# A change to a kernel

A Trainium2 kernel in Tile. Each change is traced through the code before it is run; then its result is given, and at the end why.

## The inputs

From the reference program:

~~~python
D_MODEL = 2048
BATCH = 1
SEQ = 256
DEPTH = 1
DEC_BATCH = 8
DEC_SEQ = 4
PAST_LEN = 2048
PAGE_SIZE = 128
D_CONV = D_MODEL // 2
CONV_A_WIDTH = 3
N_HEADS = 8
HEAD_DIM = 128
D_GDN = N_HEADS * HEAD_DIM
GDN_CONV_WIDTH = 4
CHUNK = 64
D_FF = 4 * D_MODEL
ALPHA = (2 * DEPTH) ** 0.25
BETA_INIT = (8 * DEPTH) ** -0.25
LN_EPS = 1e-5
NORM_EPS = 1e-6
SPLITS = (D_CONV, D_CONV, D_CONV, D_GDN, D_GDN, D_GDN, D_GDN, N_HEADS, N_HEADS, D_MODEL, D_MODEL)
D_PROJ = sum(SPLITS)
kernel_name = 'hybrid_shortconv_gdn_deepnorm_step'
_drawn_inputs = setup_inputs
def setup_inputs(seed: int = 0) -> dict:
    key = jax.random.key(seed)
    ks = jax.random.split(key, 24)
    f32 = jnp.float32
    nrm = lambda k, shape, s: jax.random.normal(k, shape, f32) * s
    col_scale = jnp.concatenate([
        jnp.ones((2 * D_CONV,), f32), jnp.full((D_CONV,), BETA_INIT, f32),
        jnp.ones((2 * D_GDN,), f32), jnp.full((D_GDN,), BETA_INIT, f32),
        jnp.ones((D_GDN + 2 * N_HEADS + 2 * D_MODEL,), f32)])
    dt = jnp.exp(jax.random.uniform(ks[5], (DEPTH, N_HEADS), f32, np.log(1e-3), np.log(1e-1)))
    return {
        'x_prompt': nrm(ks[0], (BATCH, SEQ, D_MODEL), 1.0),
        'x_sample': nrm(ks[1], (DEC_BATCH, DEC_SEQ, D_MODEL), 1.0),
        'state_conv_a': nrm(ks[2], (DEPTH, DEC_BATCH, CONV_A_WIDTH - 1, D_CONV), 1.0),
        'state_gdn_conv': nrm(ks[3], (DEPTH, DEC_BATCH, GDN_CONV_WIDTH - 1, 3 * D_GDN), 1.0),
        'state_gdn': nrm(ks[4], (DEPTH, DEC_BATCH, N_HEADS, HEAD_DIM, HEAD_DIM), 0.1),
        'w_in': nrm(ks[6], (DEPTH, D_MODEL, D_PROJ), D_MODEL ** -0.5) * col_scale,
        'conv_a_w': nrm(ks[7], (DEPTH, CONV_A_WIDTH, D_CONV), CONV_A_WIDTH ** -0.5),
        'gdn_conv_w': nrm(ks[8], (DEPTH, GDN_CONV_WIDTH, 3 * D_GDN), GDN_CONV_WIDTH ** -0.5),
        'a_log': jnp.log(jax.random.uniform(ks[9], (DEPTH, N_HEADS), f32, 1.0, 16.0)),
        'dt_bias': dt + jnp.log(-jnp.expm1(-dt)),
        'gdn_norm_w': 1.0 + nrm(ks[10], (DEPTH, HEAD_DIM), 0.02),
        'w_a_out': nrm(ks[11], (DEPTH, D_CONV, D_MODEL), BETA_INIT * D_CONV ** -0.5),
        'w_b_out': nrm(ks[12], (DEPTH, D_GDN, D_MODEL), BETA_INIT * D_GDN ** -0.5),
        'w_o': nrm(ks[13], (DEPTH, D_MODEL, D_MODEL), BETA_INIT * D_MODEL ** -0.5),
        'ln1_g': 1.0 + nrm(ks[14], (DEPTH, D_MODEL), 0.02),
        'ln1_b': nrm(ks[15], (DEPTH, D_MODEL), 0.02),
        'w_up': nrm(ks[16], (DEPTH, D_MODEL, D_FF), BETA_INIT * D_MODEL ** -0.5),
        'w_down': nrm(ks[17], (DEPTH, D_FF, D_MODEL), BETA_INIT * D_FF ** -0.5),
        'ln2_g': 1.0 + nrm(ks[18], (DEPTH, D_MODEL), 0.02),
        'ln2_b': nrm(ks[19], (DEPTH, D_MODEL), 0.02),
    }
def setup_inputs(seed=0):
    import zlib
    import numpy as np
    out = dict(_drawn_inputs(seed))
    spreads = {}
    factors = {'gdn_norm_w': 32.5, 'ln1_g': 7.372, 'ln1_b': 7.294, 'ln2_g': 8.091, 'ln2_b': 8.28}
    for name, (base, spread) in spreads.items():
        noise = np.random.default_rng([zlib.crc32(name.encode()), seed]).standard_normal(out[name].shape)
        drawn = base * np.exp(spread * noise) if base else spread * noise
        out[name] = __import__('jax').numpy.asarray(drawn.astype(out[name].dtype))
    for name, factor in factors.items():
        out[name] = (out[name] * factor).astype(out[name].dtype)
    return out
~~~

## The kernel

This version passes the check below. Parts that the changes do not touch are left out, as marked.

~~~python
from contextlib import ExitStack
import numpy as np
import concourse.bass as bass
import concourse.tile as tile
from concourse import mybir
from concourse._compat import with_exitstack
F32 = mybir.dt.float32
F32R = mybir.dt.float32r
I32 = mybir.dt.int32
AF = mybir.ActivationFunctionType
ALU = mybir.AluOpType
PSUM = bass.MemoryType.PSUM
P = 128
D = 2048
NP_ = 256
NS = 32
NT = NP_ + NS
NX = NT + 2
KT = D // P
H = 8
DFF = 8192
ALPHA = 2.0 ** 0.25
# ... lines 23 to 27 left out
GW = 256
KB = 4
AHEAD = 3
def _constants():
    k = np.arange(P)[:, None]
    m = np.arange(P)[None, :]
# ... lines 34 to 41 stand in the diff
    i = np.arange(64)[None, :]
    f["lc"] = (k % 64) <= i
    f["mbias"] = np.where((k % 64) <= i, 0.0, -1e30)
# ... lines 45 to 52 left out
    same = k // 4 == m // 4
# ... lines 54 to 81 left out
def hybrid_kernel(ctx: ExitStack, tc: tile.TileContext, A):
    nc = tc.nc
    ctx.enter_context(tc.manual_schedule())
    def pool(name, bufs=1, **kw):
        return ctx.enter_context(tc.tile_pool(name=name, bufs=bufs, **kw))
    cp = pool("cp")
    wp = pool("wp", 4)
# ... lines 89 to 93 left out
    def nm(s):
        counter[0] += 1
        return f"{s}{counter[0]}"
    def gtile():
        n = nm("g")
        return gp.tile([P, 512], F32, tag="g", name=n)
    def bc(ap, n):
        sh = list(ap.shape)
        return ap.unsqueeze(len(sh)).to_broadcast(sh + [n])
    def bmid(ap, n):
        sh = list(ap.shape)
        return ap.unsqueeze(1).to_broadcast([sh[0], n] + sh[1:])
    act, dve, pe, gps, sp = nc.scalar, nc.vector, nc.tensor, nc.gpsimd, nc.sync
    def tt(out, a, b, op):
        dve.tensor_tensor(out=out, in0=a, in1=b, op=op)
    def stt(out, a, s, b, o0, o1):
        dve.scalar_tensor_tensor(out=out, in0=a, scalar=s, in1=b, op0=o0, op1=o1)
    MUL, ADD, SUB, MIN, MAX = ALU.mult, ALU.add, ALU.subtract, ALU.min, ALU.max
    w_in = A["w_in"][0]
    blocks = []
    def add_group(W, col0, row0, nk, acts, evac, width=NT):
        gi = dict(W=W, col0=col0, acts=acts, evac=evac, width=width)
        for j in range(nk // KB):
# ... lines 117 to 122 stand in the diff
        if i >= len(blocks):
            return
        gi, r0, k0, _, _ = blocks[i]
        t = wp.tile([P, KB, GW], F32, tag="raw", name=nm("raw"))
# ... lines 127 to 141 stand in the diff
            gi["ps"] = acp.tile([P, 2, 512], F32, tag="acc", name=nm("acc"))
        ps = gi["ps"]
        h, l = his.pop(i), los.pop(i)
        ah, al = gi["acts"]()
        n = gi["width"]
        for k in range(KB):
            for t in range(2):
                o = ps[:, t, 0:n]
                wh = h[:, k, t * P:(t + 1) * P]
                wl = l[:, k, t * P:(t + 1) * P]
                xh_, xl_ = ah[:, k0 + k, 0:n], al[:, k0 + k, 0:n]
                st = first and k == 0
                en = last and k == KB - 1
# ... lines 155 to 160 stand in the diff
    cf = cp.tile([P, CF.shape[1]], F32, name="cf")
    ci = cp.tile([P, CI.shape[1]], I32, name="ci")
    def cst(n):
        a, b = CF_AT[n]
        return cf[:, a:b]
    def msk(n):
        a, b = CI_AT[n]
        return ci[:, a:b]
    ident = cst("ident")
    ones = cst("ones")
    xh = xp.tile([P, KT, NT], F32R, tag="XH", name="xh")
    xl = xp.tile([P, KT, NT], F32R, tag="XL", name="xl")
    ao = ap_.tile([P, 2, H, NT], F32, tag="ao", name="ao")
    a_f, o_f = ao[:, 0], ao[:, 1]
    hw = cp.tile([P, 24, 28], F32, name="hw")
    hwa = cp.tile([P, 8, 19], F32, name="hwa")
    lnp = cp.tile([P, 33], F32, name="lnp")
    wbar = cp.tile([P, KT, 16], F32, name="wbar")
    wba = cp.tile([P, KT, 32], F32R, name="wba")
    arow = cp.tile([P, 2, 8], F32, name="arow")
    epsc = cp.tile([P, 3], F32, name="epsc")
    stB = cp.tile([P, 24, 27], F32, name="stB")
    stA = cp.tile([P, 8, 18], F32, name="stA")
    gd = {}
    acts_x = lambda: (xh, xl)
# ... lines 186 to 197 stand in the diff
                act.copy(pad[:, 3:259], ps[:, t, 0:NP_])
                act.copy(sm[:, :, 3:7], ps[:, t, NP_:NT].rearrange("p (b s) -> p b s", s=4))
                c = cv[:, 0:312]
# ... lines 201 to 224 stand in the diff
        for sec, c0 in ((1, C_K), (0, C_Q), (2, C_V)):
            for p in range(2):
                add_group(w_in, c0 + 512 * G + GW * p, 0, KT, acts_x, conv_evac(sec, G, p))
        mark["kqv_end", G] = len(blocks)
    def h_evac(p):
        def f(ps):
            hs = gd["pool"].tile([P, 2, NT], F32, tag="hs", name=nm("hs"))
            act.copy(hs, ps[:, :, 0:NT])
            gd["hs"] = hs
        return [f]
# ... lines 235 to 242 stand in the diff
            tt(pc[:, :, 2:258], ps[:, :, 0:NP_], hs[:, :, 0:NP_], MUL)
            for t in range(2):
                sm = pc[:, t, 258:306].rearrange("p (b s) -> p b s", s=6)
# ... lines 246 to 248 left out
        def f2(ps):
            pc, cc = gd["pc"], gd["cc"]
            for t in range(2):
                ti = 2 * p + t
                c = cc[:, t, 0:304]
                dve.tensor_scalar(out=c, in0=pc[:, t, 0:304], scalar1=hwa[:, ti, 16:17], scalar2=None, op0=MUL)
                for j in range(1, 3):
                    stt(c, pc[:, t, j:j + 304], hwa[:, ti, 16 + j:17 + j], c, MUL, ADD)
                gps.tensor_copy(stA[:, ti, :].rearrange("p (g j) -> p g j", j=2),
                                pc[:, t, 256:310].rearrange("p (g s) -> p g s", s=6)[:, :, 0:2])
# ... lines 259 to 284 left out
    ph = {}
# ... lines 286 to 311 left out
    def wo_evac(p):
# ... lines 313 to 346 left out
        def sums(ps):
# ... lines 348 to 351 left out
            else:
                s2 = ph["pool"].tile([P, 2, NT], F32, tag="sg", name=nm("sq"), bufs=2)
# ... lines 354 to 356 left out
        def both(*fs):
            def f(ps):
                for g in fs:
                    g(ps)
            return f
        if p == 0:
# ... lines 363 to 369 stand in the diff
        for t, u in ((s1, da), (s2, qa)):
            pe.matmul(t[:, 0:NT], ones, u[:, 0, :], start=True, stop=False)
            pe.matmul(t[:, 0:NT], ones, u[:, 1, :], start=False, stop=True)
# ... lines 373 to 376 left out
        act.activation(va, va, AF.Sqrt, bias=epsc[:, 0:1])
        dve.reciprocal(out=av, in_=va)
        stt(nb, dm, -1.0, av, MUL, MUL)
# ... lines 380 to 385 stand in the diff
            t = ph["pool"].tile([P, 2, NT], F32, tag="yt", name=nm("x1"), bufs=2)
            tt(t, ph["dh"][:, q, 0:NT], ph["dl"][:, q, 0:NT], ADD)
            tt(t, t, bmid(av, 2), MUL)
# ... lines 389 to 399 stand in the diff
            if p == 0:
                ph["hh"] = xp.tile([P, KT, NT], F32R, tag="XH", name=nm("hh"))
                ph["hl"] = xp.tile([P, KT, NT], F32R, tag="XL", name=nm("hl"))
# ... lines 403 to 406 left out
            act.copy(w, ps[:, :, NT:NX])
            tt(q, ps[:, :, 0:NT], bmid(av, 2), MUL)
            for u in range(2):
# ... lines 410 to 418 stand in the diff
            tt(a, a, ps[:, :, 0:NT], ADD)
        if c == 3:
            return [f, lambda ps: out_tiles(p)]
        return [f]
    def out_tiles(p):
# ... lines 424 to 430 left out
        g1, g2 = gtile(), gtile()
# ... lines 432 to 464 left out
    for c in range(4):
        for p in range(8):
            add_group(A["w_up"][0], 2048 * c + GW * p, 0, KT, lambda: (ph["dh"], ph["dl"]), up_evac(c, p), NX)
        if c == 3:
            mark["down3"] = len(blocks)
        for p in range(8):
# ... lines 471 to 476 stand in the diff
    sp.dma_start(cf[:, 0:128], A["cf"][:, 0:128])
    for i in range(4):
        c = slice(512 * i, 512 * i + 512)
# ... lines 480 to 495 left out
    sp.dma_start(arow[:, 0, :], A["a_log"].to_broadcast([P, 8]))
    sp.dma_start(arow[:, 1, :], A["dt_bias"].to_broadcast([P, 8]))
# ... lines 498 to 512 stand in the diff
            for u in range(12):
                t = 12 * q + u
                pe.transpose(g[:, u * 28:u * 28 + 28], hwr[:, t * P:(t + 1) * P], ident[0:28, 0:28])
# ... lines 516 to 521 left out
        act.copy(lnp, g[:, 160:193])
        act.copy(wba[:, :, 0:16], wbar)
        tt(wba[:, :, 16:32], wbar, wba[:, :, 0:16], SUB)
# ... lines 525 to 540 stand in the diff
        u = cp.tile([P, 3, 8], F32, name="gu")
        e = cp.tile([P, 3, 8], F32, name="ge")
        w = cp.tile([P, 3, 8], F32, name="gw")
# ... lines 544 to 554 left out
        g2 = cp.tile([P, 2, 8, 2], F32, name="g2")
        tt(g2, bc(g[:, 0:2, :], 2), cst("hmask").unsqueeze(1).unsqueeze(1).to_broadcast([P, 2, 8, 2]), MUL)
        gm = cp.tile([P, 8, 8], F32, name="gm")
        tt(gm, bmid(g[:, 2, :], 8), bc(cst("bm3"), 8), MUL)
        yield
# ... lines 560 to 763 stand in the diff
        vns = T([P, P], "vns")
        act.mul(vns, pv_[:, 0:P], sc[:, 1:2])
        tt(vm, bmid(vns, 8), bc(cst("bmask"), P), MUL)
        yield
        po = gtile()
# ... lines 769 to 838 stand in the diff
        yield
        for hh in range(4):
# ... lines 841 to 850 left out
    def states():
        for q in range(6):
            pt = gtile()
# ... lines 854 to 861 left out
        for q in range(2):
            pt = gtile()
# ... lines 864 to 866 left out
            act.copy(st[0:18, 0:512], pt[0:18, :])
            c = slice(512 * q, 512 * q + 512)
            gps.dma_start(A["new_conv_a_prompt"][0, 0, :, c], st[0:2, 0:512])
# ... lines 870 to 907 stand in the diff
                for _ in sgen:
                    pass
# ... lines 910 to 915 stand in the diff
            gcm.__exit__(None, None, None)
            p3 = pool("p3")
            ph["pool"] = p3
# ... lines 919 to 928 left out
        if i == mark["down3"]:
            ph["gb"] = ph["pool"].tile([P, 2, D], F32, tag="R3", name="gb2")
# ... lines 931 to 938 stand in the diff
    final()
_INS = ['x_prompt', 'x_sample', 'state_conv_a', 'state_gdn_conv', 'state_gdn', 'w_in', 'conv_a_w', 'gdn_conv_w',
# ... lines 941 to 962 left out
~~~

## The check

Each version is built for the chip and then run in the instruction-level simulator with its race detector on. The run must end, and the outputs must be finite and agree with the reference within bounds. A version can fail by a data race, a semaphore race, a deadlock, NaN or inf, wrong values, a read of memory that it has not written, or a refusal by the build. The simulator fills memory that was never written with NaN and refuses most reads of bytes that still belong to an earlier tile. Tile gives a tile its slot at its first write; tiles of one tag take their slots in the order in which the code first writes them, while other ready work may be reordered; a deadlock over slots is found when the kernel is built.

## Change 1, to the kernel above

~~~diff
--- before.py
+++ after.py
@@ -34,8 +34,6 @@
     f = {}
     f["ident"] = k == m
     f["lcum"] = (k <= m) & (k // 64 == m // 64)
-    ms = m ^ 64
-    f["lswap"] = (k <= ms) & (k // 64 == ms // 64)
     f["lrem"] = (k > m) & (k // 64 == m // 64)
     f["ones"] = np.ones((P, P))
     f["hm"] = k // 64 == m // 64
@@ -117,6 +115,7 @@
             blocks.append((gi, row0 + j * KB * P, j * KB, j == 0, j == nk // KB - 1))
     raw, his, los = {}, {}, {}
     due = {}
+    fill = []
     def at(i, f):
         due.setdefault(i, []).append(f)
     def load(i):
@@ -127,15 +126,14 @@
         sp.dma_start(t, gi["W"][r0:r0 + KB * P, gi["col0"]:gi["col0"] + GW]
                      .rearrange("(k p) c -> p k c", p=P))
         raw[i] = t
-    def split(i):
-        if i >= len(blocks):
-            return
-        t = raw.pop(i)
-        h = wp.tile([P, KB, GW], F32R, tag="hi", name=nm("hi"))
-        l = wp.tile([P, KB, GW], F32R, tag="lo", name=nm("lo"))
-        act.copy(h, t)
-        tt(l, t, h, SUB)
-        his[i], los[i] = h, l
+    def split_hi(i):
+        if i < len(blocks):
+            his[i] = wp.tile([P, KB, GW], F32R, tag="hi", name=nm("hi"))
+            act.copy(his[i], raw[i])
+    def split_lo(i):
+        if i < len(blocks):
+            los[i] = wp.tile([P, KB, GW], F32R, tag="lo", name=nm("lo"))
+            tt(los[i], raw.pop(i), his[i], SUB)
     def matmuls(i):
         gi, r0, k0, first, last = blocks[i]
         if first:
@@ -155,6 +153,8 @@
                 pe.matmul(o, wh, xh_, start=st, stop=False)
                 pe.matmul(o, wh, xl_, start=False, stop=False)
                 pe.matmul(o, wl, xh_, start=False, stop=en)
+                if fill:
+                    fill.pop(0)()
         if last:
             for n, f in enumerate(gi["evac"]):
                 at(i + 1 + n, lambda f=f: f(ps))
@@ -186,12 +186,14 @@
     hooks = {}
     def conv_evac(sec, G, p):
         def piece(t):
+            hh = 2 * p + t
+            ti = sec * 8 + 4 * G + hh
+            tl = {}
             def f(ps):
                 gpool = gd["pool"]
-                hh = 2 * p + t
-                ti = sec * 8 + 4 * G + hh
-                pad = gpool.tile([P, 320], F32, tag="pad", name=nm("pad"), bufs=2)
-                cv = gpool.tile([P, 320], F32, tag="cv", name=nm("cv"), bufs=2)
+                w1 = gpool.tile([P, 640], F32, tag="w1", name=nm("w1"), bufs=2)
+                pad, cv = w1[:, 0:320], w1[:, 320:640]
+                tl["cv"] = cv
                 sm = pad[:, 259:315].rearrange("p (b s) -> p b s", s=7)
                 gps.memset(pad[:, 0:3], 0.0)
                 gps.tensor_copy(sm[:, :, 0:3], hw[:, ti, 0:24].rearrange("p (b j) -> p b j", j=3))
@@ -201,24 +203,26 @@
                 dve.tensor_scalar(out=c, in0=pad[:, 0:312], scalar1=hw[:, ti, 24:25], scalar2=None, op0=MUL)
                 for j in range(1, 4):
                     stt(c, pad[:, j:j + 312], hw[:, ti, 24 + j:25 + j], c, MUL, ADD)
+                gps.tensor_copy(stB[:, ti, :].rearrange("p (g j) -> p g j", j=3),
+                                pad[:, 256:319].rearrange("p (g s) -> p g s", s=7)[:, :, 0:3])
+            def f2(ps):
+                cv = tl["cv"]
                 cs = cv[:, 259:315].rearrange("p (b s) -> p b s", s=7)[:, :, 0:4]
                 if sec == 2:
-                    v = gd["v", G]
-                    act.activation(v[:, hh, :], cv[:, 0:NP_], AF.Silu)
+                    act.activation(gd["v", G][:, hh // 2, :, hh % 2, :],
+                                   cv[:, 0:NP_].rearrange("p (c x) -> p c x", c=4), AF.Silu)
                     act.activation(gd["vs", G][:, hh], cs, AF.Silu)
                 else:
-                    dst = gd["kq", G][:, hh].rearrange("p (b s) c -> p b s c", b=2)
-                    src = cv[:, 0:NP_].rearrange("p (b s c) -> p b s c", b=2, s=2)
-                    if sec == 1:
-                        dst = dst[:, :, 0:4:3, :]
-                    else:
-                        dst = dst[:, :, 1:3, :]
-                    act.activation(dst, src, AF.Silu)
+                    side_ = hh % 2 if sec == 1 else 1 - hh % 2
+                    act.activation(gd["kq", G][:, hh, :, side_, :],
+                                   cv[:, 0:NP_].rearrange("p (c x) -> p c x", c=4), AF.Silu)
                     act.activation(gd["kqs", G][:, 1 - sec, hh], cs, AF.Silu)
-                gps.tensor_copy(stB[:, ti, :].rearrange("p (g j) -> p g j", j=3),
-                                pad[:, 256:319].rearrange("p (g s) -> p g s", s=7)[:, :, 0:3])
-            return f
-        return [piece(0), piece(1)]
+            return f, f2
+        (a0, a1), (b0, b1) = piece(0), piece(1)
+        def last(ps):
+            a1(ps)
+            b1(ps)
+        return [a0, b0, last]
     mark = {}
     for G in range(2):
         mark["kqv", G] = len(blocks)
@@ -235,8 +239,8 @@
     def gc_evac(p):
         def f(ps):
             pool_ = gd["pool"]
-            pc = pool_.tile([P, 2, 312], F32, tag="pc", name=nm("pc"), bufs=1)
-            cc = pool_.tile([P, 2, 312], F32, tag="cc", name=nm("cc"), bufs=1)
+            pc, cc = (pool_.tile([P, 640], F32, tag="w1", name=nm("w1"), bufs=2).rearrange("p (t c) -> p t c", t=2)
+                      for _ in range(2))
             gd["pc"], gd["cc"] = pc, cc
             hs = gd["hs"]
             gps.memset(pc[:, :, 0:2], 0.0)
@@ -363,7 +367,7 @@
             return [resid, shift, both(scaled, sums)]
         if p < 7:
             return [resid, both(scaled, sums)]
-        return [both(resid, scaled, sums), norms]
+        return [both(resid, scaled, sums), lambda ps: None, norms]
     def norms(ps):
         qa, da = ph["qa"], ph["da"]
         s1, s2 = gtile(), gtile()
@@ -380,6 +384,7 @@
         act.mul(lnp[:, 16:32], lnp[:, 16:32], ALPHA)
         ph["acc"] = ph["pool"].tile([P, KT, NT], F32, tag="R1", name="acc")
     def residual1(p):
+        tl = {}
         def f():
             _, _, av, nb = ph["ln"]
             q = slice(2 * p, 2 * p + 2)
@@ -389,11 +394,17 @@
             for u in range(2):
                 k = 2 * p + u
                 stt(t[:, u, :], nb, lnp[:, k:k + 1], t[:, u, :], MUL, ADD)
-                act.activation(ph["acc"][:, k, :], t[:, u, :], AF.Identity, bias=lnp[:, 16 + k:17 + k], scale=ALPHA)
-        return f
+            tl["t"] = t
+        def f2():
+            for u in range(2):
+                k = 2 * p + u
+                act.activation(ph["acc"][:, k, :], tl["t"][:, u, :], AF.Identity, bias=lnp[:, 16 + k:17 + k],
+                               scale=ALPHA)
+        return f, f2
     for p in range(8):
         add_group(A["w_o"][0], GW * p, 0, KT, lambda: (ph["mh"], ph["ml"]), wo_evac(p))
     def up_evac(c, p):
+        tl = {}
         def f(ps):
             pl = ph["pool"]
             _, _, av, nb = ph["ln"]
@@ -410,9 +421,12 @@
                 stt(q[:, u, :], nb, w[:, u, 0:1], q[:, u, :], MUL, ADD)
                 act.activation(r[:, u, :], q[:, u, :], AF.Relu, bias=w[:, u, 1:2])
             tt(q, r, r, MUL)
-            act.copy(ph["hh"][:, s, :], q)
-            tt(ph["hl"][:, s, :], q, ph["hh"][:, s, :], SUB)
-        return [f]
+            tl["q"] = q
+        def f2(ps):
+            s = slice(2 * p, 2 * p + 2)
+            act.copy(ph["hh"][:, s, :], tl["q"])
+            tt(ph["hl"][:, s, :], tl["q"], ph["hh"][:, s, :], SUB)
+        return [f, f2]
     def down_evac(c, p):
         def f(ps):
             a = ph["acc"][:, 2 * p:2 * p + 2, :]
@@ -471,6 +485,11 @@
             add_group(A["w_down"][0], GW * p, 2048 * c, KT, lambda: (ph["hh"], ph["hl"]), down_evac(c, p))
     tx_cm = tc.tile_pool(name="tx", bufs=1)
     tx = tx_cm.__enter__()
+    warm = tx.tile([P, P], F32, name="warm")
+    dve.memset(warm, 0.0)
+    wps = gtile()
+    for _ in range(16):
+        pe.matmul(wps[:, 0:P], warm, warm, start=True, stop=True)
     xr = [tx.tile([P, 3, 512], F32, name=f"xr{i}") for i in range(4)]
     xpr = A["x_prompt"][0].rearrange("(b p) f -> p b f", p=P)
     xsr = A["x_sample"].rearrange("b t f -> (b t) f")
@@ -498,15 +517,14 @@
     gps.memset(epsc[:, 0:1], LN_EPS)
     gps.memset(epsc[:, 1:2], NORM_EPS)
     gps.memset(epsc[:, 2:3], 1.28e-10)
-    def x_tiles(i):
-        for kk in range(4):
-            k = 4 * i + kk
-            g = gtile()
-            for b in range(2):
-                pe.transpose(g[:, b * P:(b + 1) * P], xr[i][:, b, kk * P:(kk + 1) * P], ident)
-            pe.transpose(g[:, NP_:NT], xr[i][0:NS, 2, kk * P:(kk + 1) * P], ident[0:NS, 0:NS])
-            act.copy(xh[:, k, :], g[:, 0:NT])
-            tt(xl[:, k, :], g[:, 0:NT], xh[:, k, :], SUB)
+    def x_tile(k):
+        i, kk = k // 4, k % 4
+        g = gtile()
+        for b in range(2):
+            pe.transpose(g[:, b * P:(b + 1) * P], xr[i][:, b, kk * P:(kk + 1) * P], ident)
+        pe.transpose(g[:, NP_:NT], xr[i][0:NS, 2, kk * P:(kk + 1) * P], ident[0:NS, 0:NS])
+        act.copy(xh[:, k, :], g[:, 0:NT])
+        tt(xl[:, k, :], g[:, 0:NT], xh[:, k, :], SUB)
     def hist_tiles():
         for q in range(2):
             g = gtile()
@@ -525,16 +543,21 @@
     G_ = {}
     def gates():
         gb = gtile()
+        for u, xx in enumerate((xh, xl)):
+            for k in range(KT):
+                pe.matmul(gb[0:32, 0:NT], wba[:, k, :], xx[:, k, :],
+                          start=(k == 0 and u == 0), stop=(k == KT - 1 and u == 1))
+            yield
+        ba = gd["pool"].tile([P, 2, NT], F32, tag="hs", name="ba")[0:32, 0, :]
+        act.copy(ba, gb[0:32, 0:NT])
+        yield
+        gt = gtile()
         for t, c in enumerate((0, 128, 160)):
-            for k in range(KT):
-                for u, xx in enumerate((xh, xl)):
-                    pe.matmul(gb[:, t * 32:t * 32 + 32], xx[:, k, c:c + P], wba[:, k, :],
-                              start=(k == 0 and u == 0), stop=(k == KT - 1 and u == 1))
-            yield
-        ba = cp.tile([P, 3, 32], F32, name="ba")
+            pe.transpose(gt[:, t * 32:t * 32 + 32], ba[:, c:c + P], ident[0:32, 0:32])
+        bt = cp.tile([P, 3, 32], F32, name="bt")
         bs = cp.tile([P, 3, 16], F32, name="bs")
-        act.copy(ba, gb[:, 0:96].rearrange("p (t c) -> p t c", c=32))
-        tt(bs, ba[:, :, 0:16], ba[:, :, 16:32], ADD)
+        act.copy(bt, gt[:, 0:96].rearrange("p (t c) -> p t c", c=32))
+        tt(bs, bt[:, :, 0:16], bt[:, :, 16:32], ADD)
         be = cp.tile([P, 3, 2, 8], F32, name="be")
         beta, g = be[:, :, 0, :], be[:, :, 1, :]
         act.activation(beta, bs[:, :, 0:8], AF.Sigmoid)
@@ -560,204 +583,218 @@
         q = gtile()
         gp_ = g[:, 0:2, :]
         pe.matmul(q[:, 0:16], cst("lcum"), gp_, start=True, stop=True)
-        pe.matmul(q[:, 16:32], cst("lswap"), gp_, start=True, stop=True)
-        pe.matmul(q[:, 32:48], cst("lrem"), gp_, start=True, stop=True)
-        pe.matmul(q[:, 48:80], ones, g2.rearrange("p a b c -> p (a b c)"), start=True, stop=True)
-        pe.matmul(q[:, 80:144], ones, gm.rearrange("p a b -> p (a b)"), start=True, stop=True)
-        pe.matmul(q[:, 144:152], cst("lcums"), g[:, 2, :], start=True, stop=True)
-        pe.matmul(q[:, 152:160], cst("lrems"), g[:, 2, :], start=True, stop=True)
-        pe.matmul(q[:, 160:176], cst("lsp"), be[:, 2, :, :], start=True, stop=True)
-        ge = cp.tile([P, 144], F32, name="gexp")
-        ngc = cp.tile([P, 2, 8], F32, name="ngc")
-        neg = cp.tile([P, 2, 8], F32, name="neg")
-        act.activation(ge, q[:, 0:144], AF.Exp)
-        act.mul(ngc, q[:, 0:16].rearrange("p (b h) -> p b h", b=2), -1.0)
-        act.mul(neg, ge[:, 0:16].rearrange("p (b h) -> p b h", b=2), -1.0)
+        pe.matmul(q[:, 16:32], cst("lrem"), gp_, start=True, stop=True)
+        pe.matmul(q[:, 32:64], ones, g2.rearrange("p a b c -> p (a b c)"), start=True, stop=True)
+        pe.matmul(q[:, 64:128], ones, gm.rearrange("p a b -> p (a b)"), start=True, stop=True)
+        pe.matmul(q[:, 128:136], cst("lcums"), g[:, 2, :], start=True, stop=True)
+        pe.matmul(q[:, 136:144], cst("lrems"), g[:, 2, :], start=True, stop=True)
+        pe.matmul(q[:, 144:160], cst("lsp"), be[:, 2, :, :], start=True, stop=True)
+        ge = cp.tile([P, 96], F32, name="gexp")
+        qt = cp.tile([P, 6, 2, 8], F32, name="qt")
+        act.activation(qt[:, 0:2], q[:, 0:32].rearrange("p (q b h) -> p q b h", q=2, b=2), AF.Exp)
+        act.activation(ge, q[:, 32:128], AF.Exp)
+        act.mul(qt[:, 2], q[:, 0:16].rearrange("p (b h) -> p b h", b=2), -1.0)
+        act.mul(qt[:, 3], qt[:, 0], -1.0)
+        act.copy(qt[:, 4:6], be[:, 0:2].rearrange("p b q h -> p q b h"))
+        gpt = cp.tile([P, 6, 4, 4], F32, name="gpt")
+        gsw = cp.tile([P, 4, 4], F32, name="gsw")
+        qv = qt.rearrange("p q b (r a) -> p a q b r", a=2)
+        gv = gpt.rearrange("p q (b s) r -> p s q b r", s=2)
+        gw = gsw.rearrange("p (b s) r -> p s b r", s=2)
+        for half in range(2):
+            src = slice(64 * half, 64 * half + 64)
+            for par in range(2):
+                gps.tensor_copy(gv[64 * par:64 * par + 64, half], qv[src, par])
+                gps.tensor_copy(gw[64 - 64 * par:128 - 64 * par, half], qv[src, par, 0])
         s4 = cp.tile([P, 4, 8], F32, name="s4")
         s1 = cp.tile([P, 4, 2], F32, name="s1")
-        tt(s4, q[:, 144:176].rearrange("p (q h) -> p q h", h=8), bmid(cst("sel"), 4), MUL)
+        tt(s4, q[:, 128:160].rearrange("p (q h) -> p q h", h=8), bmid(cst("sel"), 4), MUL)
         dve.tensor_reduce(out=s1.rearrange("p a b -> p (a b)"), in_=s4.rearrange("p q (g h) -> p (q g) h", h=4),
                           axis=mybir.AxisListType.X, op=ADD)
         sx = cp.tile([P, 4, 2], F32, name="sx")
         act.activation(sx[:, 0:2, :], s1[:, 0:2, :], AF.Exp)
         dve.tensor_scalar(out=sx[:, 2, :], in0=sx[:, 0, :], scalar1=-1.0, scalar2=None, op0=MUL)
         dve.tensor_scalar(out=sx[:, 3, :], in0=s1[:, 0, :], scalar1=-1.0, scalar2=None, op0=MUL)
-        G_.update(beta=beta, g=g, ngc=ngc, neg=neg,
-                  eg=ge[:, 0:16].rearrange("p (b h) -> p b h", b=2),
-                  egs=ge[:, 16:32].rearrange("p (b h) -> p b h", b=2),
-                  kd=ge[:, 32:48].rearrange("p (b h) -> p b h", b=2),
-                  egl=ge[:, 48:80].rearrange("p (b h c) -> p b h c", b=2, c=2),
-                  egls=ge[:, 80:144].rearrange("p (b h) -> p b h", b=8),
+        G_.update(eg=gpt[:, 0], kd=gpt[:, 1], ngc=gpt[:, 2], neg=gpt[:, 3], beta=gpt[:, 4], g=gpt[:, 5], egs=gsw,
+                  egl=ge[:, 0:32].rearrange("p (b h c) -> p b h c", b=2, c=2),
+                  egls=ge[:, 32:96].rearrange("p (b h) -> p b h", b=8),
                   s_g=s1[:, 3, :], s_beta=s1[:, 2, :], s_eg=sx[:, 0, :], s_kd=sx[:, 1, :],
                   s_neg=sx[:, 2, :], s_ngc=sx[:, 3, :])
         yield
     def gdn(G):
         pl = gd["pool"]
         hs = slice(4 * G, 4 * G + 4)
+        pr = slice(2 * G, 2 * G + 2)
         kq, kqs, vf, vfs = gd["kq", G], gd["kqs", G], gd["v", G], gd["vs", G]
         S0 = pl.tile([P, 4, 8, P], F32, tag="S0", name=nm("S0"))
         for hh in range(4):
             gps.dma_start(S0[:, hh], A["state_gdn"][0, :, 4 * G + hh].rearrange("b d e -> d b e"))
         def T(shape, tag):
             return pl.tile(shape, F32, tag=tag, name=nm(tag))
-        kqf = kq.rearrange("p h (b s) c -> p (h b) s c", b=2)
-        def seg(hh, blk, s):
-            return kq[:, hh, 4 * blk + s, :]
-        sq = T([P, 8, 4, 64], "b8")
-        sqs = T([P, 2, 128], "sqs")
-        gl = T([P, 2, 4, 64], "gl")
-        act.activation(sq[:, :, 0:2, :], kqf[:, :, 0:4:3, :], AF.Square)
-        act.activation(sq[:, :, 2, :], kqf[:, :, 2, :], AF.Square)
-        act.activation(sq[:, :, 3, :], kqf[:, :, 1, :], AF.Square)
-        act.activation(sqs, kqs.rearrange("p s h b t -> p s (h b t)"), AF.Square)
-        tt(gl, bc(G_["g"][:, 0:2, hs], 64),
-           cst("lc").unsqueeze(1).unsqueeze(1).to_broadcast([P, 2, 4, 64]), MUL)
-        yield
-        gs, gr = gtile(), gtile()
-        for hh in range(4):
-            for blk in range(2):
-                c = blk * 4 + hh
-                pe.matmul(gs[:, c:c + 1], sq[:, hh * 2 + blk, 0:2, :].rearrange("p s c -> p (s c)"), ones[:, 0:1], start=True, stop=True)
-                pe.matmul(gs[:, 8 + c:9 + c], sq[:, hh * 2 + blk, 2:4, :].rearrange("p s c -> p (s c)"), ones[:, 0:1], start=True, stop=True)
-        for s in range(2):
-            pe.matmul(gs[:, 16 + s:17 + s], sqs[:, s], ones[:, 0:1], start=True, stop=True)
-        pe.matmul(gr, cst("hm"), gl.rearrange("p b h c -> p (b h c)"), start=True, stop=True)
+        def qc(ap):
+            return ap.rearrange("p c r -> p (c r)")
+        b8 = T([P, 2112], "b8")
+        vm = b8[:, 0:1024].rearrange("p (b c) -> p b c", b=8)
+        Es, Ts, Xs, junk = (b8[:, 1024 + P * u:1152 + P * u] for u in range(4))
+        kqm = b8[:, 1536:2112]
+        U128 = T([P, 8, P], "U128")
+        aT = T([P, 8, P], "aT")
+        gps.memset(kqm, 0.0)
+        for z in (U128, aT):
+            gps.memset(z, 0.0)
+        gl = T([P, 4, 2, 64], "gl")
         ss = T([P, 18], "ss")
+        red = T([P, 4, 4], "red")
+        kdec = T([P, 4, 2, P], "kdec")
+        kst, qst = (kqs[:, u].rearrange("p h b t -> p (h b t)") for u in range(2))
+        rows = (slice(0, 64), slice(64, 128))
+        for c in range(4):
+            kt = gtile()
+            kv = kt.rearrange("p (h c) -> p h c", h=4)
+            for hh in range(4):
+                pe.transpose(kv[:, hh, :], kq[:, hh, c].rearrange("p s x -> p (s x)"), ident)
+            s2 = b8[:, 512 * (c % 2):512 * (c % 2) + 512].rearrange("p (h c) -> p h c", h=4)
+            act.activation(s2, kv, AF.Square)
+            for par in range(2):
+                act.copy(kdec[rows[par], c], kv[rows[par], par::2, :])
+            dve.tensor_reduce(out=red[:, c, :], in_=s2, axis=mybir.AxisListType.X, op=ADD)
+            if c % 2:
+                yield
+        tt(gl, bc(G_["g"][:, :, pr], 64),
+           cst("lc").unsqueeze(1).unsqueeze(1).to_broadcast([P, 4, 2, 64]), MUL)
+        ssv = ss[:, 0:16].rearrange("p (a c r) -> p a c r", a=2, c=4)
+        for par in range(2):
+            act.copy(ssv[rows[par], 0], red[rows[par], :, par::2])
+            act.copy(ssv[rows[par], 1], red[rows[par], :, 1 - par::2])
+        sp2 = gtile()
+        pe.transpose(sp2[:, 0:128], kst, ident)
+        pe.transpose(sp2[:, 128:256], qst, ident)
+        kds = T([P, P], "kds")
+        act.copy(kds, sp2[:, 0:128])
+        for u in range(2):
+            act.activation(junk, sp2[:, u * P:u * P + P], AF.Square, accum_out=ss[:, 16 + u:17 + u])
+        yield
+        gr = gtile()
+        pe.matmul(gr, cst("hm"), gl.rearrange("p c r x -> p (c r x)"), start=True, stop=True)
         nr = T([P, 18], "nr")
         rn = T([P, 18], "rn")
-        act.copy(ss, gs[:, 0:18])
         act.activation(nr, ss, AF.Sqrt, bias=epsc[:, 1:2])
         dve.reciprocal(out=rn, in_=nr)
-        rk = rn[:, 0:8].rearrange("p (b h) -> p b h", b=2)
-        nk = nr[:, 0:8].rearrange("p (b h) -> p b h", b=2)
-        kdr = T([P, 2, 4], "kdr")
-        brk = T([P, 2, 4], "brk")
-        nbr = T([P, 2, 4], "nbr")
-        tt(kdr, G_["kd"][:, :, hs], rk, MUL)
-        tt(brk, G_["beta"][:, 0:2, hs], rk, MUL)
+        rk = rn[:, 0:8].rearrange("p (c r) -> p c r", c=4)
+        kdr = T([P, 4, 2], "kdr")
+        brk = T([P, 4, 2], "brk")
+        nbr = T([P, 4, 2], "nbr")
+        tt(kdr, G_["kd"][:, :, pr], rk, MUL)
+        tt(brk, G_["beta"][:, :, pr], rk, MUL)
         stt(nbr, brk, -1.0, rk, MUL, MUL)
         sc = T([P, 4], "sc")
         srk, snk = rn[:, 16:17], nr[:, 16:17]
         tt(sc[:, 0:1], G_["s_kd"][:, G:G + 1], srk, MUL)
         tt(sc[:, 1:2], G_["s_beta"][:, G:G + 1], srk, MUL)
         stt(sc[:, 2:3], sc[:, 1:2], -1.0, srk, MUL, MUL)
-        E = T([P, 2, 4, 64], "E")
-        tt(E, gr.rearrange("p (b h c) -> p b h c", b=2, h=4), bc(G_["ngc"][:, :, hs], 64), ADD)
-        Ef = E.rearrange("p b h c -> p (b h) c")
+        E = T([P, 4, 2, 64], "E")
+        tt(E, gr.rearrange("p (c r x) -> p c r x", c=4, r=2), bc(G_["ngc"][:, :, pr], 64), ADD)
+        Ef = E.rearrange("p c r x -> p (c r) x")
         tt(Ef, Ef, bmid(cst("mbias"), 8), ADD)
+        yield
         act.activation(Ef, Ef, AF.Exp)
-        kdec = T([P, 2, 4, P], "kdec")
-        yield
-        for blk in range(2):
-            for half in range(2):
-                kt = gtile()
-                r = slice(64 * half, 64 * half + 64)
-                for hh in range(4):
-                    pe.transpose(kt[:, hh * P:(hh + 1) * P],
-                                 kq[:, hh, 4 * blk + 2 * half:4 * blk + 2 * half + 2, :]
-                                 .rearrange("p s c -> p (s c)"), ident)
-                tt(kdec[r, blk], kt[r].rearrange("p (h c) -> p h c", h=4), bc(kdr[r, blk, :], P), MUL)
+        act.mul(kds, kds, sc[:, 0:1])
+        kdf = kdec.rearrange("p c r x -> p (c r) x")
+        tt(kdf, kdf, bc(qc(kdr), P), MUL)
         yield
         kkp, kqp = gtile(), gtile()
-        for blk in range(2):
+        for c in range(4):
             for hh in range(4):
-                for half in range(2):
-                    r = slice(64 * half, 64 * half + 64)
-                    c = slice((blk * 4 + hh) * 64, (blk * 4 + hh) * 64 + 64)
-                    ks_ = seg(hh, blk, 3 * half)
-                    pe.matmul(kkp[r, c], ks_, ks_, start=True, stop=True)
-                    pe.matmul(kqp[r, c], ks_, seg(hh, blk, 1 + half), start=True, stop=True)
+                par = hh % 2
+                q = (c * 2 + hh // 2) * 64
+                ks_ = kq[:, hh, c, par, :]
+                pe.matmul(kkp[rows[par], q:q + 64], ks_, ks_, start=True, stop=True)
+                pe.matmul(kqp[rows[par], q:q + 64], ks_, kq[:, hh, c, 1 - par, :], start=True, stop=True)
         nM = T([P, 8, 64], "gl")
-        b8 = T([P, 2048], "b8")
-        vm = b8[:, 0:1024].rearrange("p (b c) -> p b c", b=8)
-        Es, Ts, Xs, junk = (b8[:, 1024 + P * u:1152 + P * u] for u in range(4))
-        kss = b8[:, 1536:1792].rearrange("p (s n t) -> p s n t", s=2, t=4)
         xt = T([P, 2, 8, 64], "xt")
         X, Tm = xt[:, 0], xt[:, 1]
-        aT = T([P, 8, 64], "aT")
         U = T([P, 8, 64], "U")
-        tt(nM, Ef, bc(nbr.rearrange("p b h -> p (b h)"), 64), MUL)
+        tt(nM, Ef, bc(qc(nbr), 64), MUL)
         tt(nM, kkp.rearrange("p (q c) -> p q c", c=64), nM, MUL)
-        tt(aT, Ef, bc(rn[:, 0:8], 64), MUL)
-        tt(aT, kqp.rearrange("p (q c) -> p q c", c=64), aT, MUL)
+        tt(Ef, Ef, bc(rn[:, 0:8], 64), MUL)
+        for par in range(2):
+            tt(aT[rows[par], :, 64 - 64 * par:128 - 64 * par],
+               kqp[rows[par]].rearrange("p (q c) -> p q c", c=64), Ef[rows[par]], MUL)
         yield
         tt(U, nM, bmid(cst("mask1"), 8), MUL)
         tt(U, U, bmid(cst("i64"), 8), ADD)
         Uf, Tf = U.rearrange("p q c -> p (q c)"), Tm.rearrange("p q c -> p (q c)")
         dve.transpose(out=Tf, in_=Uf)
-        vt = [gtile(), gtile()]
-        for blk in range(2):
-            for hh in range(4):
-                pe.transpose(vt[blk][:, hh * P:(hh + 1) * P], vf[:, hh, blk * P:(blk + 1) * P], ident)
-        v = T([P, 2, 4, P], "v")
-        for blk in range(2):
-            tt(v[:, blk], vt[blk].rearrange("p (h c) -> p h c", h=4), bc(nk[:, blk, :], P), MUL)
-        yield
-        sp1, sp2 = gtile(), gtile()
-        kst, qst = (kqs[:, u].rearrange("p h b t -> p (h b t)") for u in range(2))
+        kso = T([P, 2, P], "kso")
+        pk = gtile()
+        def states_of(hh):
+            for u in range(2):
+                gps.tensor_copy(kqm[:, 32 * u:32 * u + 544].rearrange("p (b x) -> p b x", x=68)[:, :, 0:4],
+                                kqs[:, u, hh])
+            o = pk[64 * (hh % 2):64 * (hh % 2) + 64, (hh // 2) * P:(hh // 2) * P + P]
+            for b in range(8):
+                pe.matmul(o, kqm[:, 64 * b:64 * b + 64], S0[:, hh, b, :], start=(b == 0), stop=(b == 7))
+            for u in range(2):
+                act.copy(kso[32 * hh:32 * hh + 32, u, :], o[32 * u:32 * u + 32, :])
+        def pairs(out, a, b):
+            for q in range(8):
+                for par in range(2):
+                    r = rows[par]
+                    pe.matmul(out[r, q * 64:q * 64 + 64], a[r, q, :], b[r, q, :], start=True, stop=True)
+        yield
+        for s in (2, 4, 8, 16, 32):
+            px = gtile()
+            pairs(px, nM, Tm)
+            act.copy(X, px.rearrange("p (q c) -> p q c", c=64))
+            yield
+            pq = gtile()
+            pairs(pq, X, U)
+            dve.copy_predicated(U, bmid(msk(s), 8), pq.rearrange("p (q c) -> p q c", c=64))
+            if s < 32:
+                dve.transpose(out=Tf, in_=Uf)
+            if s > 2:
+                states_of({4: 0, 8: 1, 16: 2, 32: 3}[s])
+            yield
+        for par in range(2):
+            act.copy(U128[rows[par], :, 64 * par:64 * par + 64], U[rows[par]])
+        while cur[0] < mark["kqv_end", G] + 3:
+            yield
+        sp1 = gtile()
         pe.matmul(sp1[:, 0:128], kst, kst, start=True, stop=True)
         pe.matmul(sp1[:, 128:256], kst, qst, start=True, stop=True)
         pe.matmul(sp1[:, 256:384], G_["s_g"][:, G:G + 1].to_broadcast([P, P]), cst("l4"), start=True, stop=True)
-        pe.transpose(sp2[:, 0:128], kst, ident)
-        pe.transpose(sp2[:, 128:256], vfs.rearrange("p h b t -> p (h b t)"), ident)
+        pe.transpose(sp1[:, 384:512], vfs.rearrange("p h b t -> p (h b t)"), ident)
         nMs = T([P, P], "nMs")
         aTs = T([P, P], "aTs")
         Us = T([P, P], "Us")
         stt(Es, sp1[:, 256:384], G_["s_ngc"][:, G:G + 1], cst("mbias4"), ADD, ADD)
         act.activation(Es, Es, AF.Exp)
-        kds = T([P, P], "kds")
         vs = T([P, P], "vs")
-        act.mul(kds, sp2[:, 0:128], sc[:, 0:1])
-        act.mul(vs, sp2[:, 128:256], snk)
+        act.mul(vs, sp1[:, 384:512], snk)
         stt(nMs, sp1[:, 0:128], sc[:, 2:3], Es, MUL, MUL)
         stt(aTs, sp1[:, 128:256], srk, Es, MUL, MUL)
         tt(Us, nMs, cst("mask1s"), MUL)
         tt(Us, Us, ident, ADD)
         dve.transpose(out=Ts, in_=Us)
         yield
-        def pairs(out, a, b):
-            for q in range(8):
-                for half in range(2):
-                    r = slice(64 * half, 64 * half + 64)
-                    pe.matmul(out[r, q * 64:q * 64 + 64], a[r, q, :], b[r, q, :], start=True, stop=True)
-        for s in (2, 4, 8, 16, 32):
-            px = gtile()
-            pairs(px, nM, Tm)
-            if s == 2:
-                pxs = gtile()
-                pe.matmul(pxs[:, 0:P], nMs, Ts, start=True, stop=True)
-            act.copy(X, px.rearrange("p (q c) -> p q c", c=64))
-            if s == 2:
-                act.copy(Xs, pxs[:, 0:P])
-            yield
-            pq = gtile()
-            pairs(pq, X, U)
-            if s == 2:
-                pqs = gtile()
-                pe.matmul(pqs[:, 0:P], Xs, Us, start=True, stop=True)
-            dve.copy_predicated(U, bmid(msk(s), 8), pq.rearrange("p (q c) -> p q c", c=64))
-            if s < 32:
-                dve.transpose(out=Tf, in_=Uf)
-            if s == 2:
-                dve.copy_predicated(Us, msk("s"), pqs[:, 0:P])
-            yield
-        for j in range(2):
-            pk = gtile()
-            for hh in range(2):
-                for b in range(8):
-                    c = (hh * 8 + b) * 8
-                    pe.matmul(pk[:, c:c + 8], S0[:, 2 * j + hh, b, :],
-                              kqs[:, :, 2 * j + hh, b, :], start=True, stop=True)
-            pv = pk[:, 0:128].rearrange("p (n s t) -> p n s t", s=2, t=4)
-            for s in range(2):
-                act.copy(kss[:, s, 16 * j:16 * j + 16, :], pv[:, :, s, :])
-            yield
-        pt = gtile()
-        for s in range(2):
-            pe.transpose(pt[:, s * P:(s + 1) * P], kss[:, s].rearrange("p n t -> p (n t)"), ident)
+        v = T([P, 4, 2, P], "v")
+        for u in range(2):
+            vt = gtile()
+            for w in range(4):
+                pe.transpose(vt[:, w * P:(w + 1) * P], vf[:, w % 2, 2 * u + w // 2].rearrange("p a x -> p (a x)"), ident)
+            tt(v[:, 2 * u:2 * u + 2].rearrange("p c r x -> p (c r) x"), vt.rearrange("p (q x) -> p q x", q=4),
+               bc(nr[:, 4 * u:4 * u + 4], P), MUL)
+        yield
+        pxs = gtile()
+        pe.matmul(pxs[:, 0:P], nMs, Ts, start=True, stop=True)
+        act.copy(Xs, pxs[:, 0:P])
         osm = T([P, P], "osm")
-        stt(vs, pt[:, 0:P], G_["s_neg"][:, G:G + 1], vs, MUL, ADD)
-        act.mul(osm, pt[:, P:2 * P], G_["s_eg"][:, G:G + 1])
+        stt(vs, kso[:, 0, :], G_["s_neg"][:, G:G + 1], vs, MUL, ADD)
+        act.mul(osm, kso[:, 1, :], G_["s_eg"][:, G:G + 1])
+        yield
+        pqs = gtile()
+        pe.matmul(pqs[:, 0:P], Xs, Us, start=True, stop=True)
+        dve.copy_predicated(Us, msk("s"), pqs[:, 0:P])
         yield
         pv_ = gtile()
         pe.matmul(pv_[:, 0:P], Us, vs, start=True, stop=True)
@@ -769,70 +806,69 @@
         pe.matmul(po[:, 0:P], aTs, vns, start=True, stop=True)
         tt(osm, osm, po[:, 0:P], ADD)
         S = T([P, 4, P], "E")
-        o = T([P, 2, 4, P], "xt")
-        snew = 0
+        o = T([P, 4, 2, P], "xt")
         for c in range(4):
             blk, half = c // 2, c % 2
-            hp = slice(64 * half, 64 * half + 64)
-            op = slice(64 - 64 * half, 128 - 64 * half)
             if c:
-                p1 = gtile()
+                p1 = gtile().rearrange("p (h x) -> p h x", h=4)
                 for hh in range(4):
-                    pe.matmul(p1[:, hh * P:(hh + 1) * P],
-                              kq[:, hh, 4 * blk + 2 * half:4 * blk + 2 * half + 2, :]
-                              .rearrange("p s c -> p (s c)"), S[:, hh, :],
+                    pe.matmul(p1[:, hh, :], kq[:, hh, c].rearrange("p s x -> p (s x)"), S[:, hh, :],
                               start=True, stop=True)
                 for hh in range(4):
-                    stt(v[hp, blk, hh, :], p1[hp, hh * P:(hh + 1) * P], G_["neg"][hp, blk, 4 * G + hh:4 * G + hh + 1],
-                        v[hp, blk, hh, :], MUL, ADD)
-                tt(o[op, blk], p1[op].rearrange("p (h c) -> p h c", h=4), bc(G_["egs"][op, blk, hs], P), MUL)
+                    r = rows[hh % 2]
+                    stt(v[r, c, hh // 2, :], p1[r, hh, :], G_["neg"][r, c, 2 * G + hh // 2:2 * G + hh // 2 + 1],
+                        v[r, c, hh // 2, :], MUL, ADD)
+                for par in range(2):
+                    r = rows[1 - par]
+                    tt(o[r, c], p1[r, par::2, :], bc(G_["egs"][r, c, pr], P), MUL)
                 yield
             p2 = gtile()
-            for hh in range(4):
-                pe.matmul(p2[hp, hh * P:(hh + 1) * P], U[hp, blk * 4 + hh, :], v[hp, blk, hh, :],
-                          start=True, stop=True)
-            tt(v[hp, blk], p2[hp].rearrange("p (h c) -> p h c", h=4), bc(brk[hp, blk, :], P), MUL)
+            for p in range(2):
+                pe.matmul(p2[:, p * P:(p + 1) * P], U128[:, 2 * c + p, :], v[:, c, p, :], start=True, stop=True)
+            tt(v[:, c], p2[:, 0:256].rearrange("p (r x) -> p r x", r=2), bc(brk[:, c, :], P), MUL)
             yield
             p3, p4 = gtile(), gtile()
             for hh in range(4):
-                pe.matmul(p3[:, hh * P:(hh + 1) * P], kdec[hp, blk, hh, :], v[hp, blk, hh, :],
+                r = rows[hh % 2]
+                pe.matmul(p3[:, hh * P:(hh + 1) * P], kdec[r, c, hh // 2, :], v[r, c, hh // 2, :],
                           start=True, stop=True)
-            for hh in range(4):
-                pe.matmul(p4[op, hh * P:(hh + 1) * P], aT[hp, blk * 4 + hh, :], v[hp, blk, hh, :],
-                          start=True, stop=True)
+            for p in range(2):
+                pe.matmul(p4[:, p * P:(p + 1) * P], aT[:, 2 * c + p, :], v[:, c, p, :], start=True, stop=True)
+            p4v = p4[:, 0:256].rearrange("p (r x) -> p r x", r=2)
             if c == 0:
                 act.copy(S, p3.rearrange("p (h c) -> p h c", h=4))
-                act.copy(o[op, blk], p4[op].rearrange("p (h c) -> p h c", h=4))
+                act.copy(o[:, c], p4v)
             else:
                 for hh in range(4):
                     stt(S[:, hh, :], S[:, hh, :], G_["egl"][:, blk, 4 * G + hh, half:half + 1],
                         p3[:, hh * P:(hh + 1) * P], MUL, ADD)
-                tt(o[op, blk], o[op, blk], p4[op].rearrange("p (h c) -> p h c", h=4), ADD)
+                tt(o[:, c], o[:, c], p4v, ADD)
             yield
         gps.dma_start(A["new_gdn_prompt"][0, 0, hs].rearrange("h d e -> d h e"), S)
         so = T([P, 9], "so")
-        for blk in range(2):
-            for hh in range(4):
-                c = blk * 4 + hh
-                act.activation(junk, o[:, blk, hh, :], AF.Square, accum_out=so[:, c:c + 1])
+        of = o.rearrange("p c r x -> p (c r) x")
+        for q in range(8):
+            act.activation(junk, of[:, q, :], AF.Square, accum_out=so[:, q:q + 1])
         act.activation(junk, osm, AF.Square, accum_out=so[:, 8:9])
+        yield
         sq9 = T([P, 9], "sq9")
         act.mul(sq9[:, 0:8], ss[:, 8:16], 1.28e-4)
         act.mul(sq9[:, 8:9], ss[:, 17:18], 1.28e-4)
         stt(so, so, 1.0 / P, sq9, MUL, ADD)
         act.activation(so, so, AF.Sqrt, bias=epsc[:, 2:3])
         dve.reciprocal(out=so, in_=so)
-        of = o.rearrange("p b h c -> p (b h) c")
         tt(of, of, bc(so[:, 0:8], P), MUL)
         act.mul(osm, osm, so[:, 8:9])
         yield
-        for blk in range(2):
+        yield
+        for u in range(2):
             pt = gtile()
-            for hh in range(4):
-                pe.transpose(pt[:, hh * P:(hh + 1) * P], o[:, blk, hh, :], ident)
-            for half in range(2):
-                act.copy(o_f[:, hs, blk * P + 64 * half:blk * P + 64 * half + 64],
-                         pt.rearrange("p (h s c) -> p h s c", h=4, s=2)[:, :, 1 - half, :])
+            for w in range(4):
+                pe.transpose(pt[:, w * P:(w + 1) * P], of[:, 4 * u + w, :], ident)
+            pv = pt.rearrange("p (c r s x) -> p s c r x", c=2, r=2, s=2)
+            for par in range(2):
+                act.copy(o_f[:, 4 * G + par:4 * G + 4:2, P * u:P * u + P].rearrange("p r (c x) -> p c r x", c=2),
+                         pv[:, 1 - par])
         pt = gtile()
         pe.transpose(pt[:, 0:P], osm, ident)
         act.copy(o_f[:, hs, NP_:NT], pt[:, 0:P].rearrange("p (h t) -> p h t", h=4))
@@ -870,38 +906,54 @@
             gps.dma_start(A["new_conv_a_sample"][0].rearrange("b j c -> (b j) c")[:, c], st[2:18, 0:512])
             yield
     def side():
+        for _ in range(2):
+            yield
         yield from gates()
-        while cur[0] < mark["kqv_end", 0]:
-            yield
-        yield from gdn(0)
-        while cur[0] < mark["kqv_end", 1]:
-            yield
-        yield from gdn(1)
+        for G in range(2):
+            while cur[0] < mark["kqv", G] + 20:
+                yield
+            yield from gdn(G)
         while cur[0] < mark["z"]:
             yield
         yield from states()
     cur = [0]
-    x_tiles(0)
-    for i in range(AHEAD):
-        split(i)
+    for k in range(4):
+        x_tile(k)
+    his[0] = wp.tile([P, KB, GW], F32R, tag="hi", name=nm("hi"))
+    los[0] = wp.tile([P, KB, GW], F32R, tag="lo", name=nm("lo"))
+    t = raw.pop(0)
+    for k in range(0, KB, 2):
+        act.copy(his[0][:, k:k + 2], t[:, k:k + 2])
+        tt(los[0][:, k:k + 2], t[:, k:k + 2], his[0][:, k:k + 2], SUB)
+    load(4)
+    for i in range(3):
+        fill.extend(lambda k=k: x_tile(k) for k in range(4 * i + 4, 4 * i + 8))
+        matmuls(i)
+        split_hi(i + 1)
+        split_lo(i + 1)
+        load(i + 5)
+    for i in range(4, AHEAD + 3):
+        split_hi(i)
+        split_lo(i)
+        load(i + 4)
     sgen = side()
     gcm = None
     for p in range(8):
-        at(mark["up"] + 7 + 3 * p, residual1(p))
-    for i in range(len(blocks)):
+        for n, f in enumerate(residual1(p)):
+            at(mark["up"] + 6 + 4 * p + n, f)
+    for i in range(3, len(blocks)):
         cur[0] = i
-        if i in (1, 2, 3):
-            x_tiles(i)
-        if i == 3:
+        split_hi(i + AHEAD)
+        if i == 4:
             hist_tiles()
             tx_cm.__exit__(None, None, None)
             gcm = tc.tile_pool(name="gdn", bufs=1)
             gpool = gcm.__enter__()
             gd["pool"] = gpool
             for G in range(2):
-                gd["kq", G] = gpool.tile([P, 4, 8, 64], F32, tag="kq", name=f"kq{G}", bufs=2)
+                gd["kq", G] = gpool.tile([P, 4, 4, 2, 64], F32, tag="kq", name=f"kq{G}", bufs=2)
                 gd["kqs", G] = gpool.tile([P, 2, 4, 8, 4], F32, tag="kqs", name=f"kqs{G}", bufs=2)
-                gd["v", G] = gpool.tile([P, 4, NP_], F32, tag="vf", name=f"vf{G}")
+                gd["v", G] = gpool.tile([P, 2, 4, 2, 64], F32, tag="vf", name=f"vf{G}")
                 gd["vs", G] = gpool.tile([P, 4, 8, 4], F32, tag="vfs", name=f"vfs{G}")
         if i > 3 and sgen:
             if i == mark["merge"]:
@@ -910,6 +962,7 @@
                 sgen = None
             else:
                 next(sgen, None)
+        split_lo(i + AHEAD)
         for f in due.pop(i, ()):
             f()
         if i == mark["merge"]:
@@ -931,8 +984,7 @@
             act.dma_start(ph["gb"][:, 0, :], A["ln2_g"].to_broadcast([P, D]))
             act.dma_start(ph["gb"][:, 1, :], A["ln2_b"].to_broadcast([P, D]))
         matmuls(i)
-        split(i + AHEAD)
-        load(i + AHEAD + 1)
+        load(i + AHEAD + 4)
     for i in sorted(due):
         for f in due[i]:
             f()
~~~

### Trace

1. Hunks, in order.
   - Constants: `lswap` leaves the table.
   - `fill`, `split_hi`, `split_lo`: the old `split` in two parts, over wp tags raw/hi/lo, 4 slots each.
   - `matmuls`: pops one `fill` closure after each (k,t).
   - `conv_evac`: pad and cv become halves of one `w1` tile (2 slots), Silu moves to a third piece, and kq becomes [4,4,2,64] and v [2,4,2,64].
   - `gc_evac`: takes two `w1` tiles.
   - `norms` moves one block later; `residual1` and `up_evac` are split in two.
   - Warm-up: 16 matmuls into one g bank.
   - `x_tile`: one k at a time.
   - `gates`: result transposed, then `qt`, `gpt`, `gsw`.
   - `gdn`: head parity selects the partition half; `U128`, `aT`, `kso`, `kqm` are new or reshaped; p1 to p4 are re-indexed.
   - Driver: prologue for blocks 0 to 2, pool switch at i == 4, `gdn` starts at `mark["kqv", G] + 20`.

2. wp slots. The initial loads are left out; the old loop's first `load(4)` implies 0 to 3. New: `load(4)` follows the split of raw 0, loads 5, 6, 7 follow splits 1, 2, 3, and loads 8, 9 follow splits 4, 5. At i=3 split 6 frees a slot and `load(10)` takes it: raws 7, 8, 9, 10 live. For hi, 3, 4, 5 are live and 6 takes the slot of 2, whose matmuls were issued earlier. Four slots suffice, and the same holds at each later i. Near the end both splits test `i < len(blocks)`.

3. x tiles. `matmuls(0)` reads k 0..3, written before it. It pops x_tile 4..7 at its first four (k,t), and `matmuls(1)` reads 4..7. The last fill, 12..15, runs in `matmuls(2)`, before block 3. The transposes go to g banks while acc banks accumulate, so no `start` touches an open group.

4. Conv pieces. Group blocks 0..3 give evacs at 4, 5, 6. `hist_tiles` at i=4 stands before the due calls, so `hw` precedes its read. `pad[:, j:j+312]` ends at 315, and the writes cover 0:3, 3:259, 259:315. cs reaches 311 of cv's 312. Both w1 tiles stay live until i=6, and the next group asks at 8. In `gc_evac`, `pc[:, t, j:j+304]` ends at 306, where the writes end. No unwritten bytes are read.

5. Does `gdn(0)` start before its K and Q exist? The last Q block is 15 and its last evac is at 18; the start is at 20. The last V block is 23 with evac at 26, and the wait is for `mark["kqv_end", G] + 3` = 27.
   vf has one slot, and v1 is first written at block 43+3 = 46. `gdn(0)` counted by yields: 20..26 up to the first U, 27..36 for the five doublings, 37 for sp1, and 38 for the vf transposes. 38 comes before 46, so no slot cycle.

6. Gates. wba as [128,32] stationary gives gb[0:32,0:288]; three [32,128] transposes give gt[:, 0:96], the old layout. `qv[src, par]` is [64,6,2,4] against `gv[64 * par:64 * par + 64, half]`, also [64,6,2,4], with c = 2b+s and h = 2r+par. gsw holds exp(gc) of parity par at the opposite half, where `o[r, c]` with `rows[1 - par]` reads it. q columns: 16+16+32+64+8+8+16 = 160, and ge reads 32:128. Indices agree.

7. State products. kqm entries stand at 32u+68b+t, which inside slice 64b is 32u+4b+t; the largest is 63. Output rows 32u.. copy to `kso[32 * hh:32 * hh + 32, u, :]`, row 32hh+4b+t, as kss transposed gave before. kqm ends at 2112, b8's width. `junk` is 1408:1536, disjoint from it.

8. Zeros. p2 and p4 now contract over 128 partitions. `gps.memset(z, 0.0)` covers U128 and aT, and only the diagonal or off-diagonal blocks are then overwritten. So the other head's half contributes 0, and values agree.

9. `pairs`: par 0 reads rows 0..63 and writes `out[0:64]`; par 1 reads 64..127 and writes 64..127. Two row tiles share a bank but different quadrants. The Trainium skill, on PSUM, makes the conflict one of bank × quadrant, so this is clear of it.

10. p3. Quoted: `r = rows[hh % 2]`, then `pe.matmul(p3[:, hh * P:(hh + 1) * P], kdec[r, c, hh // 2, :], v[r, c, hh // 2, :]`. By hand for c=0:
    - hh=0: K is partitions 0..63, row tile 0, output partitions 0..127, bytes 0..511 of the p3 bank.
    - hh=1: K is partitions 64..127, row tile 64, output partitions 0..127, bytes 512..1023 of the same bank.
    - hh=2 returns to row tile 0, hh=3 to row tile 64.

    All four quadrants of one bank are written from both row tiles. Before, `kdec[hp, blk, hh, :]` had one hp for all four heads of a chunk, so one row tile wrote the bank.

11. Does queue order close it? No wait stands between hh=0 and hh=1: both are on the tensor engine. The Trainium skill's "TensorE: Matmul & The Clock Gate" says matmuls in different row groups run together, starts about 4 ns apart; completing in order does not keep them from overlapping. 59 omitted Each write here is 128 columns. The pattern recurs for c=0..3 and both G.

12. p1 and p2 contract over all 128 rows, as does p4, so none has the split. kkp and kqp also have K=128.

13. Tail. residual1 for p=7 runs at up+34 and up+35, and the first down evac is at up+36. up_evac p=7 f2 at up+33 writes hh 14..15, needed by down block j=3 at up+35. `norms` at up+2 precedes the up evac at up+4. These hold.

14. Weighing: the schedule, slots and indices traced hold, and the arithmetic agrees. The fault is step 10, unordered matmuls from two row tiles into one p3 bank, met at chunk 0 of `gdn(0)`. Values could look right in a model that runs matmuls one by one, but a detector of bank conflicts should report it first. The forecast is a PSUM bank conflict.

Verdict before the run: it fails with a data race (chance of passing: 25 in 100).

### Result

The version failed with a data race.

~~~text
PsumBankConflict: PSUM bank conflict (core 0): PE WRITE(g254_2378) and the earlier PE WRITE(g254_2378) both use PSUM bank 4, partitions 0-31, and nothing orders them: the earlier instruction is PE instruction #1433 and engine PE is only synchronized with PE instructions through #1408. PSUM collision: two Tensor Engine matmuls from different row tiles (stationary operands at SBUF partitions 0 and 64, tiling mode 64x128) write the same PSUM bank quadrant (partitions 0-127 and 0-127) without ordering. The PE array runs different row tiles of one tiling mode concurrently; on trn2 this is NRT error 1004 (PSUM_COLLISION) at 4 or more fp32 columns per matmul and silently wrong sums at 1-2 columns.
Prior Instruction I-2380 :  PE Matmult wait:S[DVE_49]>=203 out=[dt.float32@g254_2378_set:[[512, 128], [1, 128]]] in=[dt.float32@v224_2163_set:[[1024, 64], [1, 128]], dt.float32@kdec118_1133_set:[[1024, 64], [1, 128]]] start_tensor_calc=True stop_tensor_calc=True tile_size=(64, 128) tile_position=(0, 0) 
Current Instruction I-2381 :  PE Matmult out=[dt.float32@g254_2378_set+128:[[512, 128], [1, 128]]] in=[dt.float32@v224_2163_set+65536:[[1024, 64], [1, 128]], dt.float32@kdec118_1133_set+65536:[[1024, 64], [1, 128]]] start_tensor_calc=True stop_tensor_calc=True tile_size=(64, 128) tile_position=(64, 0) 
~~~

## Trying a fix

Step 10 already found this. g254_2378 is p3; I-2380 is hh=0 with tile_position (0, 0), and I-2381 is hh=1 at (64, 0), whose output begins at +128. Both are 64 rows deep and write partitions 0-127 of bank 4. A bank for each parity is missing.

~~~diff
--- before.py
+++ after.py
@@ -828,8 +828,8 @@
             tt(v[:, c], p2[:, 0:256].rearrange("p (r x) -> p r x", r=2), bc(brk[:, c, :], P), MUL)
             yield
-            p3, p4 = gtile(), gtile()
+            p3, p4 = [gtile(), gtile()], gtile()
             for hh in range(4):
                 r = rows[hh % 2]
-                pe.matmul(p3[:, hh * P:(hh + 1) * P], kdec[r, c, hh // 2, :], v[r, c, hh // 2, :],
+                pe.matmul(p3[hh % 2][:, hh // 2 * P:hh // 2 * P + P], kdec[r, c, hh // 2, :], v[r, c, hh // 2, :],
                           start=True, stop=True)
             for p in range(2):
@@ -837,10 +837,11 @@
             p4v = p4[:, 0:256].rearrange("p (r x) -> p r x", r=2)
             if c == 0:
-                act.copy(S, p3.rearrange("p (h c) -> p h c", h=4))
+                for par in range(2):
+                    act.copy(S[:, par::2, :], p3[par][:, 0:256].rearrange("p (r x) -> p r x", r=2))
                 act.copy(o[:, c], p4v)
             else:
                 for hh in range(4):
                     stt(S[:, hh, :], S[:, hh, :], G_["egl"][:, blk, 4 * G + hh, half:half + 1],
-                        p3[:, hh * P:(hh + 1) * P], MUL, ADD)
+                        p3[hh % 2][:, hh // 2 * P:hh // 2 * P + P], MUL, ADD)
                 tt(o[:, c], o[:, c], p4v, ADD)
             yield
~~~

Heads 0 and 2 now write one g tile from row tile 0, heads 1 and 3 another from row tile 64, so no bank receives both. S takes the same values by head. The step holds three g tiles instead of two; the slot count stands in a left-out line, and the reported bank 4 makes four slots likely. Code after chunk 0 has not run, so an index slip or a second conflict there remains the main risk. Chance of passing: 80 in 100.

The patched version passed the check.

The run confirms that the alternating row tiles into one p3 bank were the fault and this check found no second one behind it; the patched version was not run on a chip. The patch cures it: each parity has its own bank, no ordering is added, and nothing of the change is undone. It gives up one more g slot per chunk. The four slots in the forecast were a guess at a left-out line.

## Why change 1 failed

The deciding rule is in the message and on the Trainium skill's PSUM page: unordered TensorE writes from different row tiles of one tiling mode into one bank quadrant collide, even at disjoint columns. The kernel before the change used `kdec[hp, blk, hh, :]`, one `hp` for all heads of a chunk, so only one row tile wrote the bank.

A chip would be harmed: at 128 fp32 columns both sources give error 1004.

The trace in hindsight. The forecast was right. Steps 10 and 11 decided it, and both hold.

Step 2 inferred the initial loads, which are left out. Step 13 rests on `mark["up"]`, whose definition is not printed.

The patched version passed, which settles the slot and value doubts of steps 2 to 8 for this check.

To carry over. When a change makes the head index choose the operands' partition half, list row tile, output bank and quadrants for all the matmuls that no wait separates, neighbours or not. Two row tiles of one tiling mode must not write one bank quadrant without an ordering, even with disjoint columns; separate PSUM banks are one cure.
